# A change to a kernel

A Trainium2 kernel in raw Bass. Each change is traced through the code before it is run; then its result is given, and at the end why.

## The inputs

From the reference program:

~~~python
D_MODEL = 1024
BATCH = 1
SEQ = 1024
DEPTH = 1
DEC_BATCH = 8
DEC_SEQ = 8
PAST_LEN = 4096
PAGE_SIZE = 128
HEAD_DIM = 64
W_A = D_MODEL // 2
W_B = D_MODEL // 4
W_C = D_MODEL // 4
W_MIX = W_A + W_B + W_C
H_A = W_A // HEAD_DIM
KV_A = 2
REP_A = H_A // KV_A
Q_COLS = H_A * HEAD_DIM
KV_COLS = KV_A * HEAD_DIM
L_CMP = 32
SEL_BLOCK = 64
TOP_K = 16
N_LOCAL_FORCED = 2
FORCE_SCORE = 1.0e4
WINDOW = 512
WIN_QBLK = 128
SEL_QBLK = 64
CONV_B = 31
GN_GROUPS = 4
CONV_C = 4
LRU_BLOCKS = 4
LRU_BW = W_C // LRU_BLOCKS
LRU_C = 8.0
NUM_BUCKETS = 32
MAX_DISTANCE = 128
SM_SCALE = HEAD_DIM ** -0.5
EPS = 1e-6
NEG = -1e30
_SIZES = (Q_COLS, KV_COLS, KV_COLS, KV_COLS, KV_COLS, KV_COLS, KV_COLS, 3 * H_A, W_A, 2 * W_B, W_B, W_C, W_C)
D_IN = Q_COLS + 6 * KV_COLS + 3 * H_A + W_A + 3 * W_B + 2 * W_C
kernel_name = 'hymba_nsa_conformer_rglru_step'
~~~

The reference program's inputs, by name, type and shape:

~~~text
x_prompt: float32 [1, 1024, 1024]
x_sample: float32 [8, 8, 1024]
cache_cmp_k: float32 [1, 320, 128, 2, 64]
cache_cmp_v: float32 [1, 320, 128, 2, 64]
cache_sel_k: float32 [1, 320, 128, 2, 64]
cache_sel_v: float32 [1, 320, 128, 2, 64]
cache_win_k: float32 [1, 8, 512, 2, 64]
cache_win_v: float32 [1, 8, 512, 2, 64]
state_conv_b: float32 [1, 8, 30, 256]
state_conv_c: float32 [1, 8, 3, 256]
state_rglru: float32 [1, 8, 256]
page_table: int32 [8, 32]
rel_bias: float32 [32, 8]
g_pre: float32 [1, 1024]
g_post: float32 [1, 1024]
w_in: float32 [1, 1024, 3096]
w_out: float32 [1, 1024, 1024]
w_cmp_k: float32 [1, 32, 64]
w_cmp_v: float32 [1, 32, 64]
conv_b_w: float32 [1, 31, 256]
conv_b_b: float32 [1, 256]
gn_gain: float32 [1, 256]
gn_bias: float32 [1, 256]
w_pw_b: float32 [1, 256, 256]
conv_c_w: float32 [1, 4, 256]
conv_c_b: float32 [1, 256]
w_lru_a: float32 [1, 4, 64, 64]
b_lru_a: float32 [1, 256]
w_lru_x: float32 [1, 4, 64, 64]
b_lru_x: float32 [1, 256]
lru_lambda: float32 [1, 256]
~~~

## The kernel

This version passes the check below. Parts that the changes do not touch are left out, as marked.

~~~python
from contextlib import ExitStack
import numpy as np
import concourse.bass as bass
from concourse import mybir
F32 = mybir.dt.float32
I32 = mybir.dt.int32
ALU = mybir.AluOpType
ACT = mybir.ActivationFunctionType
X = mybir.AxisListType.X
P = 128
D = 1024
T = 1024
NB = 8
DS = 8
S = NB * DS
TOK = T + S
NT = T // P
KD = D // P
HD = 64
G = 2
R = 4
H = G * R
# ... lines 23 to 25 left out
WIN = 512
L_CMP = 32
# ... lines 28 to 31 left out
BUCKETS = 32
MAX_DIST = 128
CB_W = 31
CC_W = 4
EPS = 1e-6
NEG = -1e30
FORCE = 1e4
Q = S
CHUNKS = [(0, 384), (384, 352), (736, 352)]
def columns(widths):
    at, out = 0, {}
# ... lines 43 to 46 left out
GLU_V, GLU_G, XC, ZB, ZC, QT, KC, VC, KS, VS, KW, VW, ZA = 0, 2, 4, 6, 8, 10, 14, 15, 16, 17, 18, 19, 20
# ... lines 48 to 53 left out
NEAR = 4
BIAS_COLS = dict(cmp=NCB, near=L_CMP * NEAR, new=DS, win=WIN)
# ... lines 56 to 62 stand in the diff
    nf = np.maximum(n, 1).astype(np.float32)
    large = half + (np.log(nf / np.float32(half)) / np.float32(np.log(MAX_DIST / half)) * (BUCKETS - half)).astype(np.int32)
    return np.where(n < half, n, np.minimum(large, BUCKETS - 1))
def one_hot_tables():
    p = np.arange(P)
    dist, masked = [], []
# ... lines 69 to 71 left out
    for t in range(DS):
# ... lines 73 to 79 left out
        d = (WIN + t - (WIN // P * p[None, :] + np.arange(WIN // P)[:, None])).ravel()
        dist.append(d), masked.append((d < 0) | (d >= WIN))
# ... lines 82 to 92 stand in the diff
    def put(name, v):
        a, n = CST_AT[name]
# ... lines 95 to 105 left out
    b2, g, t, r = row // Q, row // 32 % G, row // R % DS, row % R
# ... lines 107 to 113 left out
def program(nc, dram, outs, scratch):
    with ExitStack() as ctx:
        def sb(name, shape, dt=F32):
            return ctx.enter_context(nc.sbuf_tensor(name, shape, dt))
        def sem(name):
            return ctx.enter_context(nc.semaphore(name))
        sizes = dict(stage=2 * 2048, wcmp=2048, ring=2 * D, xT=KD * TOK, proj=NPROJ * TOK)
        at, total = {}, 0
# ... lines 122 to 124 left out
        MAIN = sb("main", [P, total])
        def main(name, n=None, off=0):
            a = at[name] + off
            return MAIN[:, a:a + (sizes[name] - off if n is None else n)]
        FREE = at["proj"] + 6 * TOK
        stage = main("stage").rearrange("p (h n) -> p h n", h=2)
        wcmp = main("wcmp")
        ring = main("ring").rearrange("p (s n) -> p s n", s=2)
        xT = main("xT").rearrange("p (k t) -> p k t", k=KD)
# ... lines 134 to 142 stand in the diff
            a, n = CST_AT[name]
            return cst[:, a:a + n]
# ... lines 145 to 147 left out
        ident = c_("ident")
        pages = sb("pages", [P, NB], I32)
# ... lines 150 to 155 stand in the diff
        dec_bias = sb("dec_bias", [P, NBIAS])
        kcn = sb("kcn", [P, NB, P])
        vcn = sb("vcn", [P, NB, P])
        half = sb("half", [P, 2, P])
        ext_b = sb("ext_b", [P, 2, NB, CB_W - 1 + DS])
        ext_c = sb("ext_c", [P, 2, NB, CC_W - 1 + DS])
        h0 = sb("h0", [P, 2, NB])
# ... lines 163 to 166 left out
        w_gate = late[:, 1088:1088 + KD * 3 * H].rearrange("p (k c) -> p k c", k=KD)
        ssq = sb("ssq", [P, 9])
        rstd = sb("rstd", [P, 9])
        spl = sb("spl", [P, 2 * 8])
        cwb = sb("cwb", [P, 2 * 256 + 4 * P])
# ... lines 172 to 175 left out
        def bank(b, n=1):
            return PS[:, 512 * b:512 * (b + n)]
        ld_cst, ld_par, ld_oh, ld_rel, ld_st, ld_pg, ld_wc, ld_wbc, ld_wcmp, ld_wcmp_v = [
# ... lines 179 to 186 stand in the diff
        proj_ps = [sem(f"proj_ps{s}") for s in range(2)]
        proj_sb = [sem(f"proj_sb{s}") for s in range(2)]
        mail = [sem("mail0"), sem("mail1")]
        taken = [sem("taken0"), sem("taken1")]
        glu_sig, u_done, uc_done, conv_done, sq_ready, norm_done = [
            sem(n) for n in ("glu_sig", "u_done", "uc_done", "conv_done", "sq_ready", "norm_done")]
        bz_silu, gates_done, h_done, c_done, scan_in, silu_n = [
            sem(n) for n in ("bz_silu", "gates_done", "h_done", "c_done", "scan_in", "silu_n")]
        a_done, th_done, th_sqrt, mean_sq, rms = [sem(n) for n in ("a_done", "th_done", "th_sqrt", "mean_sq", "rms")]
        var_rt = sem("var_rt")
        st_sb, so_out, out_done = sem("st_sb"), sem("so_out"), sem("out_done")
        scan_done = sem("scan_done")
        gate_done, gates_sb = sem("gate_done"), sem("gates_sb")
        SEM = {}
        def mail_bank(m):
            return bank(6 + m % 2)
        def post(pe, m, last):
            last.then_inc(mail[m % 2], 1)
        def bank_free(eng, m):
            if m >= 2:
# ... lines 207 to 253 stand in the diff
                    pool.wait_ge(k_compressed, 1)
                    pool.dma_start(wcmp, dram["w_cmp_v"].to_broadcast([P, L_CMP * HD])).then_inc(ld_wcmp_v, 16)
                for h in range(2):
                    if n >= 1:
                        pool.wait_ge(stage_free[h], n)
# ... lines 259 to 275 stand in the diff
                act.activation(rstd[0:rows, n:n + 1], rstd[0:rows, n:n + 1], ACT.Sqrt).then_inc(rms, 1)
            for n in range(9):
                rows = P if n < NT else S
                act.wait_ge(ld_x[n], 16)
                act.drain()
# ... lines 281 to 309 stand in the diff
            act.drain()
            if step == 0:
                for c in range(2):
                    act.activation(proj[:, GLU_G + c, :], proj[:, GLU_G + c, :], ACT.Sigmoid).then_inc(glu_sig, 1)
            if step == 1:
                for c in range(2):
                    act.activation(proj[:, ZB + c, :], proj[:, ZB + c, :], ACT.Silu)
            if step == 2:
# ... lines 318 to 335 stand in the diff
            act.wait_ge(ld_par, 16)
            act.activation(spl[:, 0:2], p_("lam", 0, 2), ACT.Abs)
            act.drain()
            act.activation(spl[:, 2:4], spl[:, 0:2], ACT.Exp, scale=-1.0).then_inc(a_done, 1)
        def act_softplus_log(act):
            act.wait_ge(th_done, 1)
            act.activation(spl[:, 6:8], spl[:, 4:6], ACT.Ln).then_inc(a_done, 1)
# ... lines 343 to 351 left out
        def act_decay(act, step):
            for c in range(2):
                if step == 0:
                    act.wait_ge(scan_in, c + 1)
                    act.activation(i_gate[c], r_gate(c), ACT.Tanh, scale=spl[:, 10 + c:11 + c]).then_inc(a_done, 1)
                    act.drain()
                    act.activation(r_gate(c), r_gate(c), ACT.Exp, scale=spl[:, 12 + c:13 + c]).then_inc(a_done, 1)
                else:
                    act.wait_ge(th_done, c + 2)
                    act.activation(i_gate[c], i_gate[c], ACT.Sqrt).then_inc(th_sqrt, 1)
# ... lines 362 to 373 left out
        def act_last_states(act):
            posted(act, M_H)
            act.activation(so[0:1 + NB, 4, :], mail_bank(M_H)[0:1 + NB, 0:256], ACT.Copy).then_inc(taken[M_H % 2], 1)
            act.wait_ge(taken[M_H % 2], M_H // 2 + 1)
            act.drain().then_inc(st_sb, 1)
        def act_branch_gates(act):
            for j, (t0, n) in enumerate(CHUNKS):
                posted(act, M_G + j)
                act.activation(gates_t[0:3 * H, t0:t0 + n], mail_bank(M_G + j)[0:3 * H, 0:n], ACT.Sigmoid).then_inc(taken[(M_G + j) % 2], 1)
                act.wait_ge(taken[(M_G + j) % 2], (M_G + j) // 2 + 1)
                act.drain().then_inc(gates_sb, 1)
        def act_turn_gates(act):
            posted(act, M_GT)
            act.activation(gate_n[:, :, :], mail_bank(M_GT)[:, 0:NT * 3 * H].rearrange("p (n c) -> p n c", n=NT), ACT.Copy)
            act.activation(gate_t[:, :], mail_bank(M_GT)[0:S, NT * 3 * H:(NT + 1) * 3 * H], ACT.Copy)
            act.drain()
            act.drain().then_inc(taken[M_GT % 2], 1)
            act.drain().then_inc(gate_done, 1)
        conv = [proj[:, GLU_G + c, :] for c in range(2)]
        uu = [proj[:, GLU_V + c, :] for c in range(2)]
# ... lines 394 to 417 stand in the diff
                dve.wait_ge(sq_done, n + 1)
                dve.tensor_scalar(rstd[0:rows, n:n + 1], ssq[0:rows, n:n + 1], 1.0 / D, EPS, ALU.mult, ALU.add).then_inc(mean_sq, 1)
            def scale(n):
                rows = P if n < NT else S
# ... lines 422 to 424 left out
                dve.tensor_scalar(xn[0:rows, n, :], xn[0:rows, n, :], rstd[0:rows, n:n + 1], None, ALU.mult).then_inc(x_scaled, 1)
            def evac(n):
                w = P if n < NT else S
# ... lines 428 to 434 stand in the diff
                if n < 9:
# ... lines 436 to 438 left out
                if n >= 2:
# ... lines 440 to 462 stand in the diff
            dve.drain()
            for c in range(2):
                dve.tensor_copy(ext_b[:, c, :, CB_W - 1:], uu[c][:, T:].rearrange("p (b t) -> p b t", b=NB))
            dve.drain()
# ... lines 467 to 473 stand in the diff
        def taps(dve, dst, src, ext, width, w, b):
# ... lines 475 to 486 left out
        def dve_conv_c(dve):
            for c in range(2):
                taps(dve, uc[c], proj[:, XC + c, :], ext_c[:, c], CC_W, lambda k: p_("conv_c_w", c * CC_W + k), p_("conv_c_b", c))
            dve.drain()
            dve.drain().then_inc(uc_done, 1)
# ... lines 492 to 516 left out
        def dve_decay(dve):
            dve.wait_ge(gates_done, 1)
            for c in range(2):
                dve.tensor_tensor(uc[c], uc[c], i_gate[c], ALU.mult).then_inc(scan_in, 1)
# ... lines 521 to 526 stand in the diff
                dve.scalar_tensor_tensor(th, sq, 1.0, th, ALU.add, ALU.mult)
                dve.drain().then_inc(th_done, 1)
        def dve_scan(dve):
            for c in range(2):
                a, th, iu = r_gate(c), i_gate[c], uc[c]
# ... lines 532 to 536 left out
                dve.tensor_tensor(starts(iu), starts(iu), h0[:, c, :], ALU.add)
# ... lines 538 to 547 stand in the diff
                m = M_MEAN + k
                posted(dve, m)
                y = conv[c][:, t0:t0 + n]
                dve.tensor_tensor(y, y, mail_bank(m)[:, 0:n], ALU.subtract).then_inc(taken[m % 2], 1)
                dve.wait_ge(taken[m % 2], m // 2 + 1)
# ... lines 553 to 567 left out
        def dve_pointwise(dve):
            dve.wait_ge(bz_silu, 1)
            for k, (c, t0, n) in enumerate(CC):
                m = M_PW + k
# ... lines 572 to 638 stand in the diff
            for k, (c, t0, n) in enumerate(CC + CC):
                m = M_GATE + k
                bank_free(pe, m)
                post(pe, m, pe.matmul(mail_bank(m)[:, 0:n], (w_a if k < 6 else w_x)[:, c, :], uc[c][:, t0:t0 + n], start=True, stop=True))
# ... lines 643 to 662 left out
        def pe_last_states(pe):
            pe.wait_ge(h_done, 2)
            m = M_H
            bank_free(pe, m)
            for c in range(2):
                last = pe.transpose(mail_bank(m)[0:1 + NB, c * P:(c + 1) * P], i_gate[c][:, T - 1::DS], ident)
            post(pe, m, last)
# ... lines 670 to 683 left out
        def carve(a, n):
            return MAIN[:, a:a + n]
# ... lines 686 to 697 left out
        gap, lsum, wgt = carve(a1 + 7232, 32), carve(a1 + 7264, 16), carve(a1 + 7280, 32)
# ... lines 699 to 705 stand in the diff
        NEW = PAST
# ... lines 707 to 745 left out
        for n in names:
            assert n not in SEM
            SEM[n] = sem(n)
        kd_ld, vd_ld, kw_ld, vw_ld, dp_sb, dv = [[sem(f"{n}{b}") for b in range(2)] for n in
                                                               "kd_ld vd_ld kw_ld vw_ld dp_sb dv".split()]
        nat_sb = [sem("nat_sb0"), sem("nat_sb1")]
# ... lines 752 to 758 stand in the diff
                w = P if n < NT else S
# ... lines 760 to 863 left out
        def act_prompt_exp(act):
            act.wait_ge(SEM["cmp_max"], 1)
            act.activation(sc, sc, ACT.Exp).then_inc(SEM["cmp_exp"], 1)
# ... lines 867 to 897 left out
        def dve_decode_queries(dve):
# ... lines 899 to 901 left out
            for g in range(G):
                rows = slice(g * HD, (g + 1) * HD)
# ... lines 904 to 907 left out
        def dve_new_values(dve):
            wait_projections(dve, 10)
# ... lines 910 to 918 stand in the diff
            bank_free(pe, M_TG)
# ... lines 920 to 954 left out
        def act_decode_exp(act):
            act.wait_ge(SEM["dc_sub"], 1)
            act.activation(scd, scd, ACT.Exp).then_inc(SEM["dc_exp"], 1)
# ... lines 958 to 1259 left out
            def turn(k):
                for g in range(G):
                    pe.wait_ge(SEM["p_sb"], 2 * k + g + 1)
                    if k >= 1:
                        pe.wait_ge(SEM["t_sb"], 2 * (k - 1) + g + 1)
                    for e in range(width(k) // P):
                        last = pe.transpose(bank(4 + g)[:, e * P:(e + 1) * P], prob[:, k % 2, g, e * P:(e + 1) * P], ident)
                    last.then_inc(SEM["t_ps"], 1)
# ... lines 1268 to 1313 left out
        NC = PAST // 512
# ... lines 1315 to 1585 left out
        N_NAT = 16 + 2 * NB
# ... lines 1587 to 1595 stand in the diff
            sp.wait_ge(out_done, 16 * 3)
            sp.wait_ge(so_out, 16 * N_SO)
# ... lines 1598 to 1605 left out
        @block.scalar
# ... lines 1607 to 1644 stand in the diff
            act_prompt_turn(act)
            act_branch_a_gates(act, 2, 4)
            act_pairs(act)
            act_decode(act)
# ... lines 1649 to 1678 stand in the diff
            dve_pairs_prepare(dve)
# ... lines 1680 to 1682 left out
            dve_output(dve)
# ... lines 1684 to 1708 stand in the diff
            pe_prompt_turn(pe)
# ... lines 1710 to 1730 left out
    w_tiles = np.stack([k_major(w_in[:, c]).reshape(P, KD * P) for c in tiles])
    rows = np.concatenate([pair(0, r) for r in range(R)] + [np.arange(512, 1024)])
# ... lines 1733 to 1746 left out
               wk=np.tile(i["w_cmp_k"][0].T, (2, 1)), wv=np.tile(i["w_cmp_v"][0].T, (2, 1)))
# ... lines 1748 to 1754 left out
        "w_tiles": w_tiles,
# ... lines 1756 to 1771 left out
_OUTS = [(1, T, D), (NB, DS, D)] + [_KV_P, _KV_S] * 4 + [_WIN_P, _WIN_S] * 2 \
# ... lines 1773 to 1777 left out
    arrays, dram = {}, {}
# ... lines 1779 to 1781 left out
        dram[name] = nc.dram_tensor(f"in_{name}_dram", a.shape, mybir.dt.from_np(a.dtype), kind="ExternalInput").ap()
    outs = [nc.dram_tensor(f"out_{n}_dram", shape, F32, kind="ExternalOutput").ap() for n, shape in enumerate(_OUTS)]
    strip = nc.dram_tensor("bias_strip", (H, P, SKEW), F32, kind="Internal").ap()
# ... lines 1785 to 1788 left out
~~~

## The check

Each version is built for the chip and then run in the instruction-level simulator with its race detector on. The run must end, and the outputs must be finite and agree with the reference within bounds. A version can fail by a data race, a semaphore race, a deadlock, NaN or inf, wrong values, a read of memory that it has not written, or a refusal by the build. The simulator fills memory that was never written with NaN and refuses most reads of bytes that still belong to an earlier tile.

## Change 1, to the kernel above

~~~diff
--- before.py
+++ after.py
@@ -56,7 +56,11 @@
 OH_DEC = 8 * P
 SKEW = 3 * P
 BIAS_AT, NBIAS = columns(BIAS_COLS)
-NOH = OH_DEC + DS * NBIAS + SKEW
+OH_STRIP = OH_DEC
+OH_MASK = OH_STRIP + SKEW
+OH_TOK = OH_MASK + NBIAS
+OH_BIAS = OH_TOK + P
+NOH = OH_BIAS + 2 * NBIAS
 def bucket(dist):
     n = np.maximum(np.asarray(dist), 0)
     half = BUCKETS // 2
@@ -82,11 +86,20 @@
     strip = 2 * P - 1 - np.arange(SKEW)
     dist.append(strip), masked.append(strip < 0)
     dist, masked = np.concatenate(dist), np.concatenate(masked)
-    oh = np.zeros((BUCKETS + 1, dist.size), np.float32)
+    oh = np.zeros((BUCKETS, dist.size), np.float32)
     oh[bucket(dist), np.arange(dist.size)] = 1.0
-    oh[:BUCKETS, masked] = 0.0
-    oh[BUCKETS, masked] = 1.0
-    return oh
+    oh[:, masked] = 0.0
+    o = np.zeros((P, NOH), np.float32)
+    dec = slice(OH_DEC, OH_DEC + DS * NBIAS)
+    for at, cols in ((0, slice(0, OH_DEC)), (OH_STRIP, slice(OH_DEC + DS * NBIAS, None))):
+        n = masked[cols].size
+        o[:BUCKETS, at:at + n] = oh[:, cols]
+        o[BUCKETS, at:at + n] = masked[cols]
+    o[:DS, OH_MASK:OH_MASK + NBIAS] = masked[dec].reshape(DS, NBIAS)
+    o[:DS, OH_TOK:OH_TOK + P] = np.where(np.arange(P)[None, :] % 32 // R == np.arange(DS)[:, None], NEG, 0.0)
+    tok = oh[:, dec].reshape(BUCKETS, 2, 4, NBIAS).transpose(2, 0, 1, 3)
+    o[:, OH_BIAS:] = tok.reshape(P, 2 * NBIAS)
+    return o
 def constant_pack():
     c = np.zeros((P, NCST), np.float32)
     p = np.arange(P)[:, None]
@@ -134,9 +147,9 @@
         proj_flat = main("proj")
         proj = proj_flat.rearrange("p (c t) -> p c t", c=NPROJ)
         xn = main("proj", 9 * D).rearrange("p (n d) -> p n d", n=9)
-        oh = main("proj", NOH, 9 * D)[0:BUCKETS + 1, :]
+        oh = main("proj", NOH, 9 * D)
         states = main("proj", 4 * 256, 9 * D + NOH)
-        tok_tab = main("proj", DS * P, 10 * D + NOH)[0:BUCKETS + 1, :].rearrange("p (t q) -> p t q", t=DS)
+        tok_tab = main("proj", 2 * P, 10 * D + NOH).rearrange("p (v q) -> p v q", v=2)
         cst = sb("cst", [P, NCST])
         par = sb("par", [P, NPAR])
         def c_(name):
@@ -150,6 +163,7 @@
         row16 = sb("row16", [P, NB], I32)
         row8 = sb("row8", [P, NB, 2], I32)
         tab = sb("tab", [P, H])
+        tab4 = sb("tab4", [P, H])
         rel = sb("rel", [P, 2 * H])
         diag = sb("diag", [P, H + 1, 2 * P])
         cbias = sb("cbias", [P, H, 60])
@@ -179,8 +193,8 @@
             sem(n) for n in ("ld_cst", "ld_par", "ld_oh", "ld_rel", "ld_st", "ld_pg", "ld_wc", "ld_wbc", "ld_wcmp", "ld_wcmp_v")]
         ld_x = [sem(f"ld_x{n}") for n in range(9)]
         w_ld = [sem(f"w_ld{s}") for s in range(2)]
-        sq_done, x_scaled, x_turned, xt_done, tab_done, oh_used = [
-            sem(n) for n in ("sq_done", "x_scaled", "x_turned", "xt_done", "tab_done", "oh_used")]
+        sq_done, x_scaled, x_turned, xt_done, tab_done, pads_done = [
+            sem(n) for n in ("sq_done", "x_scaled", "x_turned", "xt_done", "tab_done", "pads_done")]
         startup_evac, strip_out, strip_in = sem("startup_evac"), sem("strip_out"), sem("strip_in")
         rows_ready, stage_ld, stage_free = sem("rows_ready"), [sem("stage_ld0"), sem("stage_ld1")], [sem("stage_free0"), sem("stage_free1")]
         k_compressed = sem("k_compressed")
@@ -207,47 +221,54 @@
                 eng.wait_ge(taken[m % 2], m // 2)
         def posted(eng, m):
             eng.wait_ge(mail[m % 2], m // 2 + 1)
-        counts = dict(ST=2, G=3, GT=1, GATE=12, MEAN=6, VAR=6, H=1, PW=6, KT=2, VC=1, PC=4, TG=1, DC=1, IMP=1, DPT=1, MASK=1, VN=2)
+        counts = dict(TB=2, DB=2, STC=1, GATE=12, G=3, GT=1, H=1, STB=1, MEAN=6, VAR=6, PW=6, KT=2, VC=1, PC=4, TG=1, DC=1, IMP=1, DPT=1, MASK=1, VN=2)
         first, total_mail = columns(counts)
-        M_ST, M_G, M_GT, M_GATE, M_MEAN, M_VAR, M_H, M_PW, M_KT, M_VC, M_PC, M_TG, M_DC, M_IMP, M_DPT, M_MASK, M_VN = [first[n][0] for n in counts]
+        (M_TB, M_DB, M_STC, M_GATE, M_G, M_GT, M_H, M_STB, M_MEAN, M_VAR, M_PW,
+         M_KT, M_VC, M_PC, M_TG, M_DC, M_IMP, M_DPT, M_MASK, M_VN) = [first[n][0] for n in counts]
+        PORDER = [2, 0, 1, 3, 4, 5, 6, 7, 8, 9, 10, 11]
         CC = [(c, t0, n) for c in range(2) for t0, n in CHUNKS]
         block = ctx.enter_context(nc.Block())
         def sp_startup(sp):
             sp.dma_start(cst[:, :], dram["constants"]).then_inc(ld_cst, 16)
-            for n in range(NT):
+            for n in range(3):
+                sp.dma_start(xn[:, n, :], dram["x_prompt"][n * P:(n + 1) * P, :]).then_inc(ld_x[n], 16)
+            for s in range(2):
+                sp.dma_start(ring[:, s, :], dram["w_tiles"][2 * PORDER[0] + s]).then_inc(w_ld[s], 16)
+            for n in range(3, NT):
                 sp.dma_start(xn[:, n, :], dram["x_prompt"][n * P:(n + 1) * P, :]).then_inc(ld_x[n], 16)
             sp.dma_start(xn[0:S, 8, :], dram["x_sample"]).then_inc(ld_x[8], 16)
-            for s in range(2):
-                sp.dma_start(ring[:, s, :], dram["w_tiles"][s]).then_inc(w_ld[s], 16)
-            sp.wait_ge(startup_evac, 5)
+        def sp_strip(sp):
+            sp.wait_ge(startup_evac, 4)
             sp.dma_start(scratch["strip"], strip[0:H, :].rearrange("h (o c) -> h o c", o=1).to_broadcast([H, P, SKEW])).then_inc(strip_out, 16)
+        def sp_skew(sp):
             sp.wait_ge(strip_out, 16)
             sp.dma_start(diag[:, 1:, :], scratch["skewed"]).then_inc(strip_in, 16)
         def sp_project(sp, a, b):
-            with sp.Fori(a, b) as i:
+            for n in range(a, b):
                 for s in range(2):
-                    sp.wait_ge(proj_ps[s], i)
-                    sp.dma_start(ring[:, s, :], dram["w_tiles"][bass.ds(i * 2 + s, 1)].rearrange("a p n -> (a p) n")).then_inc(w_ld[s], 16)
+                    sp.wait_ge(proj_ps[s], n)
+                    sp.dma_start(ring[:, s, :], dram["w_tiles"][2 * PORDER[n] + s]).then_inc(w_ld[s], 16)
         def sp_states(sp):
             sp.dma_start(outs[15][0, :, 0:CB_W - 1 - DS, :], dram["state_conv_b"][:, DS:, :]).then_inc(out_done, 16)
             sp.wait_ge(st_sb, 1)
-            sp.dma_start(outs[14][0, 0], so[0:CB_W - 1, 0, :]).then_inc(so_out, 16)
-            sp.dma_start(outs[15][0, :, CB_W - 1 - DS:, :], so[0:S, 1, :]).then_inc(so_out, 16)
-            sp.wait_ge(st_sb, 2)
             sp.dma_start(outs[16][0, 0], so[0:3, 2, :]).then_inc(so_out, 16)
             for b in range(NB):
                 sp.dma_start(outs[17][0, b], so[b * DS + DS - 3:(b + 1) * DS, 3, :]).then_inc(so_out, 16)
-            sp.wait_ge(st_sb, 3)
+            sp.wait_ge(st_sb, 2)
             sp.dma_start(outs[18][0], so[0:1, 4, :]).then_inc(so_out, 16)
             sp.dma_start(outs[19][0], so[1:1 + NB, 4, :]).then_inc(so_out, 16)
+            sp.wait_ge(st_sb, 3)
+            sp.dma_start(outs[14][0, 0], so[0:CB_W - 1, 0, :]).then_inc(so_out, 16)
+            sp.dma_start(outs[15][0, :, CB_W - 1 - DS:, :], so[0:S, 1, :]).then_inc(so_out, 16)
         strip = late[:, 0:SKEW]
         gates_t = proj[:, 18, :]
         so = proj_flat[0:S, 22 * TOK:22 * TOK + 5 * 256].rearrange("p (a c) -> p a c", a=5)
         def pool_startup(pool):
             pool.memset(cbias[:, :, 0:24], 0.0)
-            pool.memset(cbias[:, :, 32:60], NEG).then_inc(tab_done, 1)
+            pool.memset(cbias[:, :, 32:60], NEG).then_inc(pads_done, 1)
         def pool_compress(pool):
             pool.wait_ge(rows_ready, 1)
+            pool.wait_ge(ld_x[8], 16)
             for n in range(2 * NB):
                 src = dram["cmp_k"] if n < NB else dram["cmp_v"]
                 if n == NB:
@@ -259,17 +280,20 @@
                     pool.indirect_dma_start(stage[:, h, :], None, src,
                                             bass.IndirectOffsetOnAxis(row8[:, n % NB, h:h + 1], 0)).then_inc(stage_ld[h], 16)
         def act_startup(act):
-            act.dma_start(rel[0:BUCKETS, 0:H], dram["rel_bias"]).then_inc(ld_rel, 16)
-            act.dma_start(rel[0:BUCKETS, H:2 * H], dram["rel_bias"][BUCKETS - 1:BUCKETS, :].to_broadcast([BUCKETS, H])).then_inc(ld_rel, 16)
+            for u in range(4):
+                act.dma_start(rel[u * BUCKETS:(u + 1) * BUCKETS, 0:H], dram["rel_bias"]).then_inc(ld_rel, 16)
+            act.dma_start(rel[:, H:2 * H], dram["rel_bias"][BUCKETS - 1:BUCKETS, :].to_broadcast([P, H])).then_inc(ld_rel, 16)
             act.dma_start(pages[:, :], dram["pages"]).then_inc(ld_pg, 16)
             act.dma_start(par[:, :], dram["parameters"]).then_inc(ld_par, 16)
-            act.dma_start(oh, dram["one_hot"]).then_inc(ld_oh, 16)
-            act.dma_start(wcmp, dram["w_cmp_k"].to_broadcast([P, L_CMP * HD])).then_inc(ld_wcmp, 16)
-            act.dma_start(states[0:120, 0:512].rearrange("p (a c) -> p a c", a=2), dram["state_conv_b"].rearrange("(a b) t c -> (b t) a c", a=2)).then_inc(ld_st, 16)
-            act.dma_start(states[0:24, 512:768], dram["state_conv_c"]).then_inc(ld_st, 16)
-            act.dma_start(states[0:NB, 768:1024], dram["state_rglru"]).then_inc(ld_st, 16)
-            act.dma_start(w_gate[:, :, :], dram["w_gate"]).then_inc(ld_wc, 16)
-            act.dma_start(cwb[:, :], dram["w_small"]).then_inc(ld_wbc, 16)
+            def loads():
+                act.dma_start(oh[:, OH_BIAS:], dram["one_hot"][:, OH_BIAS:]).then_inc(ld_oh, 16)
+                act.dma_start(oh[0:BUCKETS + 1, 0:OH_BIAS], dram["one_hot"][0:BUCKETS + 1, 0:OH_BIAS]).then_inc(ld_oh, 16)
+                act.dma_start(states[0:120, 0:512].rearrange("p (a c) -> p a c", a=2), dram["state_conv_b"].rearrange("(a b) t c -> (b t) a c", a=2)).then_inc(ld_st, 16)
+                act.dma_start(states[0:24, 512:768], dram["state_conv_c"]).then_inc(ld_st, 16)
+                act.dma_start(states[0:NB, 768:1024], dram["state_rglru"]).then_inc(ld_st, 16)
+                act.dma_start(wcmp, dram["w_cmp_k"].to_broadcast([P, L_CMP * HD])).then_inc(ld_wcmp, 16)
+                act.dma_start(cwb[:, :], dram["w_small"]).then_inc(ld_wbc, 16)
+                act.dma_start(w_gate[:, :, :], dram["w_gate"]).then_inc(ld_wc, 16)
             def root(n):
                 rows = P if n < NT else S
                 act.wait_ge(mean_sq, n + 1)
@@ -281,29 +305,38 @@
                 act.activation(late[0:rows, 0:D], xn[0:rows, n, :], ACT.Square, accum_out=ssq[0:rows, n:n + 1]).then_inc(sq_done, 1)
                 if n >= 1:
                     root(n - 1)
+                if n == 4:
+                    loads()
             root(8)
-            act.wait_ge(oh_used, 1)
-            act.wait_ge(tab_done, 2)
-            act.activation(cbias[:, :, 24:32], bank(6)[:, 448:512].rearrange("p (x h) -> p h x", h=H), ACT.Copy).then_inc(startup_evac, 1)
-            act.activation(dec_bias[:, 0:NBIAS - WIN], bank(4)[:, 0:NBIAS - WIN], ACT.Copy).then_inc(startup_evac, 1)
-            act.activation(dec_bias[:, NBIAS - WIN:], bank(5), ACT.Copy).then_inc(startup_evac, 1)
-            act.activation(h0[:, :, :], bank(6)[:, 432:448].rearrange("p (c b) -> p c b", c=2), ACT.Copy).then_inc(startup_evac, 1)
+        def act_tables(act):
+            posted(act, M_TB)
+            act.wait_ge(pads_done, 1)
             act.wait_ge(sq_done, 9)
-            act.activation(strip[0:H, :], bank(6)[0:H, 0:SKEW], ACT.Copy, scale=-1.0).then_inc(startup_evac, 1)
-            act.activation(ext_c[:, :, :, 0:CC_W - 1], bank(6)[:, 384:432].rearrange("p (c b t) -> p c b t", c=2, b=NB), ACT.Copy).then_inc(startup_evac, 1)
-            for c in range(2):
-                last = act.activation(ext_b[:, c, :, 0:CB_W - 1],
-                                      bank(7)[:, 240 * c:240 * (c + 1)].rearrange("p (b t) -> p b t", b=NB), ACT.Copy)
-            last.then_inc(startup_evac, 1)
-            for s in range(2):
-                act.activation(spl[:, 14 + s:15 + s], c_("page4"), ACT.Copy).then_inc(proj_sb[s], 1)
+            b = mail_bank(M_TB)
+            act.activation(strip[0:H, :], b[0:H, 0:SKEW], ACT.Copy, scale=-1.0).then_inc(startup_evac, 1)
+            act.activation(cbias[:, :, 24:32], b[:, 448:512].rearrange("p (x h) -> p h x", h=H), ACT.Copy).then_inc(startup_evac, 1)
+            act.activation(h0[:, :, :], b[:, 432:448].rearrange("p (c b) -> p c b", c=2), ACT.Copy).then_inc(startup_evac, 1)
+            act.activation(ext_c[:, :, :, 0:CC_W - 1], b[:, 384:432].rearrange("p (c b t) -> p c b t", c=2, b=NB), ACT.Copy).then_inc(startup_evac, 1)
+            act.wait_ge(startup_evac, 4)
+            act.drain().then_inc(taken[M_TB % 2], 1)
+            posted(act, M_TB + 1)
+            b = mail_bank(M_TB + 1)
+            act.activation(ext_b[:, 0, :, 0:CB_W - 1], b[:, 0:240].rearrange("p (b t) -> p b t", b=NB), ACT.Copy).then_inc(startup_evac, 1)
+            act.activation(ext_b[:, 1, :, 0:CB_W - 1], b[:, 240:480].rearrange("p (b t) -> p b t", b=NB), ACT.Copy).then_inc(startup_evac, 1)
+            act.wait_ge(startup_evac, 6)
+            act.drain().then_inc(taken[(M_TB + 1) % 2], 1)
+            posted(act, M_DB)
+            act.activation(dec_bias[:, 0:NBIAS - WIN], mail_bank(M_DB)[:, 0:NBIAS - WIN], ACT.Copy).then_inc(taken[M_DB % 2], 1)
+            posted(act, M_DB + 1)
+            act.activation(dec_bias[:, NBIAS - WIN:], mail_bank(M_DB + 1), ACT.Copy).then_inc(taken[(M_DB + 1) % 2], 1)
         def act_project(act, a, b):
-            with act.Fori(a, b) as i:
+            n0, n1 = CHUNKS[0][1], CHUNKS[1][1]
+            for n in range(a, b):
                 for s in range(2):
-                    act.wait_ge(proj_ps[s], i + 1)
-                    n0, n1 = CHUNKS[0][1], CHUNKS[1][1]
-                    act.activation(proj_flat[:, bass.ds(i * 2 * TOK + s * TOK, n0)], bank(3 * s)[:, 0:n0], ACT.Copy)
-                    act.activation(proj_flat[:, bass.ds(i * 2 * TOK + (s * TOK + n0), 2 * n1)].rearrange("p (c n) -> p c n", c=2),
+                    o = proj[:, 2 * PORDER[n] + s, :]
+                    act.wait_ge(proj_ps[s], n + 1)
+                    act.activation(o[:, 0:n0], bank(3 * s)[:, 0:n0], ACT.Copy)
+                    act.activation(o[:, n0:].rearrange("p (c n) -> p c n", c=2),
                                    bank(3 * s + 1, 2).rearrange("p (c n) -> p c n", c=2)[:, :, 0:n1], ACT.Copy)
                     act.drain().then_inc(proj_sb[s], 1)
         def act_bc_inputs(act, step):
@@ -318,18 +351,12 @@
                 for c in range(2):
                     act.activation(proj[:, ZC + c, :], proj[:, ZC + c, :], ACT.Silu)
                 act.drain().then_inc(bz_silu, 1)
-        def act_states(act):
-            posted(act, M_ST)
-            act.activation(so[0:CB_W - 1, 0, :], mail_bank(M_ST)[0:CB_W - 1, 0:256], ACT.Copy)
-            act.activation(so[0:S, 1, :], mail_bank(M_ST)[0:S, 256:512], ACT.Copy)
+        def act_states(act, m, a, rows):
+            posted(act, m)
+            act.activation(so[0:rows, a, :], mail_bank(m)[0:rows, 0:256], ACT.Copy)
+            act.activation(so[0:S, a + 1, :], mail_bank(m)[0:S, 256:512], ACT.Copy)
             act.drain()
-            act.drain().then_inc(taken[0], 1)
-            act.drain().then_inc(st_sb, 1)
-            posted(act, M_ST + 1)
-            act.activation(so[0:3, 2, :], mail_bank(M_ST + 1)[0:3, 0:256], ACT.Copy)
-            act.activation(so[0:S, 3, :], mail_bank(M_ST + 1)[0:S, 256:512], ACT.Copy)
-            act.drain()
-            act.drain().then_inc(taken[1], 1)
+            act.drain().then_inc(taken[m % 2], 1)
             act.drain().then_inc(st_sb, 1)
         r_gate = lambda c: proj[:, XC + c, :]
         def act_softplus(act):
@@ -394,24 +421,28 @@
         uc = [proj[:, 16 + c, :] for c in range(2)]
         i_gate = [proj[:, 19 + c, :] for c in range(2)]
         scr2 = [proj[:, 21, :], scr]
-        def dve_startup(dve):
-            dve.wait_ge(ld_rel, 32)
-            dve.memset(tab[BUCKETS:BUCKETS + 1, :], NEG)
-            dve.tensor_tensor(tab[0:BUCKETS, :], rel[0:BUCKETS, 0:H], rel[0:BUCKETS, H:2 * H], ALU.subtract)
-            dve.memset(tok_tab, 0.0)
-            dve.drain()
-            for t in range(DS):
-                for b2 in range(2):
-                    dve.tensor_copy(tok_tab[:, t, b2 * Q:(b2 + 1) * Q].rearrange("p (g t r) -> p g t r", g=G, r=R)[:, :, t, :],
-                                    tab[0:BUCKETS + 1, :].rearrange("p (g r) -> p g r", g=G))
+        def dve_rows(dve):
+            dve.wait_ge(ld_pg, 16)
             dve.wait_ge(ld_cst, 16)
-            dve.drain().then_inc(tab_done, 1)
-            dve.wait_ge(ld_pg, 16)
             dve.tensor_scalar(row16[:, :], pages[:, :], 4.0, c_("page4"), ALU.mult, ALU.add)
             dve.drain()
             for h in range(2):
                 last = dve.tensor_scalar(row8[:, :, h], row16[:, :], 2.0, float(h), ALU.mult, ALU.add)
             last.then_inc(rows_ready, 1)
+        def dve_tables(dve):
+            dve.wait_ge(ld_rel, 80)
+            dve.memset(tab[BUCKETS:BUCKETS + 1, :], NEG)
+            dve.tensor_tensor(tab[0:BUCKETS, :], rel[0:BUCKETS, 0:H], rel[0:BUCKETS, H:2 * H], ALU.subtract)
+            dve.tensor_tensor(tab4[:, :], rel[:, 0:H], rel[:, H:2 * H], ALU.subtract)
+            dve.memset(tok_tab, 0.0)
+            dve.drain()
+            for t in range(DS):
+                u = slice(t % 4 * BUCKETS, (t % 4 + 1) * BUCKETS)
+                for b2 in range(2):
+                    dve.tensor_copy(tok_tab[u, t // 4, b2 * Q:(b2 + 1) * Q].rearrange("p (g t r) -> p g t r", g=G, r=R)[:, :, t, :],
+                                    tab4[u, :].rearrange("p (g r) -> p g r", g=G))
+            dve.drain().then_inc(tab_done, 1)
+        def dve_startup(dve):
             dve.wait_ge(ld_par, 16)
             def square(n):
                 rows = P if n < NT else S
@@ -428,7 +459,7 @@
                 for h in range(2):
                     m = 2 * n + h
                     dve.wait_ge(x_turned, m + 1)
-                    src = bank(m % 4).rearrange("p (k t) -> p k t", k=4)[:, :, 0:w]
+                    src = bank(6 + m % 2).rearrange("p (k t) -> p k t", k=4)[:, :, 0:w]
                     g = p_("g_pre", 4 * h, 4).rearrange("p (k o) -> p k o", o=1).to_broadcast([P, 4, w])
                     dve.tensor_tensor(xT[:, 4 * h:4 * h + 4, n * P:n * P + w], src, g, ALU.mult).then_inc(xt_done, 1)
             for n in range(11):
@@ -440,23 +471,27 @@
                     evac(n - 2)
         def dve_compress(dve, v, b0, b1):
             dst = vcn if v else kcn
-            dve.wait_ge(ld_wcmp_v if v else ld_wcmp, 16)
             w = wcmp.rearrange("p (j d) -> p j d", j=L_CMP)
-            with dve.Fori(b0, b1) as b:
+            for b in range(b0, b1):
+                if b == 0:
+                    dve.wait_ge(ld_wcmp_v if v else ld_wcmp, 16)
                 for h in range(2):
-                    dve.wait_ge(stage_ld[h], 16 * b + 16 * (NB * v + 1))
+                    dve.wait_ge(stage_ld[h], 16 * (b + NB * v + 1))
                     for g in range(G):
                         rows = stage[:, h, :].rearrange("p (j g d) -> p j g d", j=16, g=G)[:, :, g, :]
                         dve.tensor_tensor(rows, rows, w[:, 16 * h:16 * h + 16, :], ALU.mult)
                     dve.drain()
-                    dve.tensor_reduce(half[:, h, :], stage[:, h, :].rearrange("p (j c) -> p c j", j=16), X, ALU.add).then_inc(stage_free[h], 1)
-                dve.drain()
-                dve.tensor_tensor(dst[:, bass.ds(b, 1), :].rearrange("p o c -> p (o c)"), half[:, 0, :], half[:, 1, :], ALU.add)
+                    for n in (1024, 512, 256):
+                        dve.tensor_tensor(stage[:, h, 0:n], stage[:, h, 0:n], stage[:, h, n:2 * n], ALU.add)
+                        dve.drain()
+                    dve.tensor_tensor(half[:, h, :], stage[:, h, 0:P], stage[:, h, P:2 * P], ALU.add).then_inc(stage_free[h], 1)
+                dve.drain()
+                dve.tensor_tensor(dst[:, b, :], half[:, 0, :], half[:, 1, :], ALU.add)
                 dve.drain()
             if b1 == NB:
                 dve.drain().then_inc(k_compressed, 1)
         def dve_u(dve):
-            dve.wait_ge(startup_evac, 7)
+            dve.wait_ge(startup_evac, 6)
             for c in range(2):
                 dve.wait_ge(glu_sig, c + 1)
                 dve.tensor_tensor(uu[c], uu[c], proj[:, GLU_G + c, :], ALU.mult)
@@ -467,7 +502,8 @@
             dve.drain().then_inc(u_done, 1)
         def dve_xc(dve):
             for s in range(2):
-                dve.wait_ge(proj_sb[s], 1 + 3)
+                dve.wait_ge(proj_sb[s], PORDER.index(2) + 1)
+            dve.wait_ge(startup_evac, 4)
             for c in range(2):
                 dve.tensor_copy(ext_c[:, c, :, CC_W - 1:], proj[:, XC + c, T:].rearrange("p (b t) -> p b t", b=NB))
             dve.drain()
@@ -521,6 +557,7 @@
             for c in range(2):
                 a, th, iu = r_gate(c), i_gate[c], uc[c]
                 dve.wait_ge(a_done, 2 + 2 * (c + 1))
+                dve.wait_ge(strip_out, 16)
                 sq = scr
                 dve.tensor_tensor(sq, a, a, ALU.mult)
                 dve.drain()
@@ -538,10 +575,11 @@
                 dve.memset(starts(a), 0.0)
                 dve.drain()
                 dve.tensor_tensor_scan(th, a, iu, 0.0, ALU.mult, ALU.add).then_inc(h_done, 1)
-                dve.drain()
-                if c == 0:
-                    dve.wait_ge(bz_silu, 1)
-                dve.tensor_tensor(proj[:, ZC + c, :], proj[:, ZC + c, :], th, ALU.mult)
+        def dve_scan_gated(dve):
+            dve.wait_ge(bz_silu, 1)
+            dve.wait_ge(h_done, 2)
+            for c in range(2):
+                dve.tensor_tensor(proj[:, ZC + c, :], proj[:, ZC + c, :], i_gate[c], ALU.mult)
             dve.drain().then_inc(scan_done, 1)
         def dve_mean(dve):
             for k, (c, t0, n) in enumerate(CC):
@@ -572,67 +610,97 @@
                 posted(dve, m)
                 z = proj[:, ZB + c, t0:t0 + n]
                 dve.tensor_tensor(z, z, mail_bank(m)[:, 0:n], ALU.mult).then_inc(taken[m % 2], 1)
-        TABLES_AT = 5
         def pe_tables(pe):
-            pe.wait_ge(ld_oh, 16)
-            pe.wait_ge(tab_done, 2)
+            pe.wait_ge(ld_oh, 32)
+            pe.wait_ge(tab_done, 1)
+            pe.wait_ge(ld_st, 48)
+            pe.wait_ge(xt_done, 18)
             K = BUCKETS + 1
+            b = mail_bank(M_TB)
+            pe.matmul(b[0:H, 0:SKEW], tab[0:K, :], oh[0:K, OH_STRIP:OH_STRIP + SKEW], start=True, stop=True)
             for n in range(8):
-                pe.matmul(bank(6)[:, 448 + n * H:448 + (n + 1) * H], oh[:, n * P:(n + 1) * P], tab[0:K, :], start=True, stop=True)
-            for first, n, b in ((0, NBIAS - WIN, 4), (NBIAS - WIN, WIN, 5)):
-                for t in range(DS):
-                    a = OH_DEC + t * NBIAS + first
-                    pe.matmul(bank(b)[:, 0:n], tok_tab[:, t, :], oh[:, a:a + n], start=(t == 0), stop=(t == DS - 1))
-            pe.matmul(bank(6)[0:H, 0:SKEW], tab[0:K, :], oh[:, NOH - SKEW:], start=True, stop=True)
-            pe.wait_ge(ld_st, 48)
+                pe.matmul(b[:, 448 + n * H:448 + (n + 1) * H], oh[0:K, n * P:(n + 1) * P], tab[0:K, :], start=True, stop=True)
             for c in range(2):
-                cols = slice(c * P, (c + 1) * P)
-                pe.transpose(bank(6)[:, 384 + 24 * c:408 + 24 * c], states[0:24, 512 + c * P:512 + (c + 1) * P], ident[0:24, 0:24])
-                pe.transpose(bank(6)[:, 432 + NB * c:440 + NB * c], states[0:NB, 768 + c * P:768 + (c + 1) * P], ident[0:NB, 0:NB])
+                pe.transpose(b[:, 384 + 24 * c:408 + 24 * c], states[0:24, 512 + c * P:512 + (c + 1) * P], ident[0:24, 0:24])
+                last = pe.transpose(b[:, 432 + NB * c:440 + NB * c], states[0:NB, 768 + c * P:768 + (c + 1) * P], ident[0:NB, 0:NB])
+            post(pe, M_TB, last)
+            b = mail_bank(M_TB + 1)
+            for c in range(2):
                 for a in range(2):
-                    last = pe.transpose(bank(7)[:, 240 * c + 120 * a:240 * c + 120 * (a + 1)],
+                    last = pe.transpose(b[:, 240 * c + 120 * a:240 * c + 120 * (a + 1)],
                                         states[0:120, 256 * a + c * P:256 * a + (c + 1) * P], ident[0:120, 0:120])
-            last.then_inc(oh_used, 1)
+            post(pe, M_TB + 1, last)
+            for m, first, n in ((M_DB, 0, NBIAS - WIN), (M_DB + 1, NBIAS - WIN, WIN)):
+                bank_free(pe, m)
+                b = mail_bank(m)[:, 0:n]
+                pe.matmul(b, oh[0:DS, OH_TOK:OH_TOK + P], oh[0:DS, OH_MASK + first:OH_MASK + first + n], start=True, stop=False)
+                for v in range(2):
+                    a = OH_BIAS + v * NBIAS + first
+                    last = pe.matmul(b, tok_tab[:, v, :], oh[:, a:a + n], start=False, stop=(v == 1))
+                post(pe, m, last)
         def pe_startup(pe):
             pe.wait_ge(ld_cst, 16)
-            for n in range(9):
-                if n == TABLES_AT:
-                    pe_tables(pe)
+            def turn(n):
                 pe.wait_ge(x_scaled, n + 1)
                 rows = P if n < NT else S
                 for h in range(2):
                     m = 2 * n + h
-                    if m >= 4:
-                        pe.wait_ge(xt_done, m - 3)
+                    if m >= 2:
+                        pe.wait_ge(xt_done, m - 1)
                     for k in range(4):
                         kk = 4 * h + k
-                        last = pe.transpose(bank(m % 4)[:, k * P:k * P + rows], xn[0:rows, n, kk * P:(kk + 1) * P], ident[0:rows, 0:rows])
+                        last = pe.transpose(bank(6 + m % 2)[:, k * P:k * P + rows], xn[0:rows, n, kk * P:(kk + 1) * P], ident[0:rows, 0:rows])
                     last.then_inc(x_turned, 1)
-            pe.wait_ge(xt_done, 18)
+            def chunk(s, j):
+                t0, n = CHUNKS[j]
+                pe.wait_ge(xt_done, 2 * ((t0 + n - 1) // P) + 2)
+                pe.wait_ge(w_ld[s], 16)
+                for k in range(KD):
+                    last = pe.matmul(bank(3 * s + j)[:, 0:n], ring[:, s, k * P:(k + 1) * P], xT[:, k, t0:t0 + n], start=(k == 0), stop=(k == KD - 1))
+                if j == 2:
+                    last.then_inc(proj_ps[s], 1)
+            for n in range(3):
+                turn(n)
+            chunk(0, 0)
+            turn(3)
+            chunk(1, 0)
+            turn(4)
+            turn(5)
+            chunk(0, 1)
+            turn(6)
+            chunk(1, 1)
+            turn(7)
+            turn(8)
+            chunk(0, 2)
+            chunk(1, 2)
         def pe_project(pe, a, b):
-            with pe.Fori(a, b) as i:
+            for n in range(a, b):
                 for s in range(2):
-                    pe.wait_ge(w_ld[s], i * 16 + 16)
-                    pe.wait_ge(proj_sb[s], i + 1)
-                    for j, (t0, n) in enumerate(CHUNKS):
+                    pe.wait_ge(w_ld[s], 16 * (n + 1))
+                    pe.wait_ge(proj_sb[s], n)
+                    for j, (t0, w) in enumerate(CHUNKS):
                         for k in range(KD):
-                            last = pe.matmul(bank(3 * s + j)[:, 0:n], ring[:, s, k * P:(k + 1) * P],
-                                             xT[:, k, t0:t0 + n], start=(k == 0), stop=(k == KD - 1))
+                            last = pe.matmul(bank(3 * s + j)[:, 0:w], ring[:, s, k * P:(k + 1) * P],
+                                             xT[:, k, t0:t0 + w], start=(k == 0), stop=(k == KD - 1))
                     last.then_inc(proj_ps[s], 1)
-        def pe_states(pe):
-            pe.wait_ge(startup_evac, 7)
-            pe.wait_ge(u_done, 1)
-            b = mail_bank(M_ST)
-            for c in range(2):
-                pe.transpose(b[0:CB_W - 1, c * P:(c + 1) * P], uu[c][:, T - CB_W + 1:T], ident)
-                last = pe.transpose(b[0:S, 256 + c * P:256 + (c + 1) * P], uu[c][:, T:], ident)
-            post(pe, M_ST, last)
-            b = mail_bank(M_ST + 1)
+        def pe_states_c(pe):
+            for s in range(2):
+                pe.wait_ge(proj_sb[s], PORDER.index(2) + 1)
+            b = mail_bank(M_STC)
+            bank_free(pe, M_STC)
             for c in range(2):
                 x = proj[:, XC + c, :]
                 pe.transpose(b[0:3, c * P:(c + 1) * P], x[:, T - 3:T], ident)
                 last = pe.transpose(b[0:S, 256 + c * P:256 + (c + 1) * P], x[:, T:], ident)
-            post(pe, M_ST + 1, last)
+            post(pe, M_STC, last)
+        def pe_states_b(pe):
+            pe.wait_ge(u_done, 1)
+            b = mail_bank(M_STB)
+            bank_free(pe, M_STB)
+            for c in range(2):
+                pe.transpose(b[0:CB_W - 1, c * P:(c + 1) * P], uu[c][:, T - CB_W + 1:T], ident)
+                last = pe.transpose(b[0:S, 256 + c * P:256 + (c + 1) * P], uu[c][:, T:], ident)
+            post(pe, M_STB, last)
         def pe_gates(pe):
             pe.wait_ge(ld_wbc, 16)
             pe.wait_ge(uc_done, 1)
@@ -699,7 +767,7 @@
         vct = carve(a1 + 7312, P)
         ocmp = carve(a1 + 7440, R * P)
         assert a1 + 7952 <= FREE
-        sc = carve(0, 2048)
+        sc = carve(at["proj"], 2048)
         kd = carve(0, 2 * PAST).rearrange("p (b n) -> p b n", b=2)
         vd = carve(X0, 2 * PAST).rearrange("p (b n) -> p b n", b=2)
         selectors = main("wcmp", 4 * 3 * P)
@@ -752,7 +820,7 @@
         xo_ld, y_st = [sem(f"xo_ld{b}") for b in range(3)], [sem(f"y_st{b}") for b in range(3)]
         def wait_projections(eng, i=NPROJ // 2):
             for s in range(2):
-                eng.wait_ge(proj_sb[s], 1 + i)
+                eng.wait_ge(proj_sb[s], i)
         def pe_natural(pe):
             wait_projections(pe)
             for n in range(9):
@@ -910,9 +978,9 @@
             for k, c in enumerate((VS, VW)):
                 dve.tensor_copy(vnt.rearrange("p (b k t) -> p b k t", b=NB, k=2)[:, :, k, :], proj[:, c, T:].rearrange("p (b t) -> p b t", b=NB))
             dve.drain().then_inc(SEM["vnt_ready"], 1)
-        def act_selectors(act):
-            act.wait_ge(k_compressed, 2)
-            act.dma_start(selectors, dram["selectors"]).then_inc(SEM["ld_sel"], 16)
+        def sp_selectors(sp):
+            sp.wait_ge(k_compressed, 2)
+            sp.dma_start(selectors, dram["selectors"]).then_inc(SEM["ld_sel"], 16)
         def pe_decode_cmp(pe):
             pe.wait_ge(SEM["ld_sel"], 16)
             pe.wait_ge(gate_done, 1)
@@ -1587,9 +1655,14 @@
         @block.sync
         def _(sp):
             sp_startup(sp)
-            sp_project(sp, 1, 9)
+            sp_project(sp, 1, 2)
+            sp_strip(sp)
+            sp_project(sp, 2, 3)
+            sp_skew(sp)
+            sp_project(sp, 3, 9)
             sp_states(sp)
             sp_project(sp, 9, 12)
+            sp_selectors(sp)
             sp_natural(sp)
             sp_decode(sp)
             sp_output(sp)
@@ -1607,38 +1680,41 @@
         def _(act):
             act_startup(act)
             act_softplus(act)
-            act_project(act, 0, 2)
-            act_bc_inputs(act, 0)
             act_softplus_log(act)
-            act_project(act, 2, 4)
-            act_states(act)
-            act_branch_gates(act)
-            act_turn_gates(act)
-            act_bc_inputs(act, 1)
-            act_project(act, 4, 5)
+            act_project(act, 0, 1)
+            act_tables(act)
+            act_project(act, 1, 2)
+            act_states(act, M_STC, 2, 3)
             act_gates(act)
             act_decay(act, 0)
+            act_decay(act, 1)
+            act_project(act, 2, 3)
+            act_bc_inputs(act, 0)
+            act_branch_gates(act)
+            act_project(act, 3, 4)
+            act_turn_gates(act)
+            act_last_states(act)
+            act_bc_inputs(act, 1)
+            act_states(act, M_STB, 0, CB_W - 1)
+            act_project(act, 4, 5)
             act_bc_inputs(act, 2)
-            act_project(act, 5, 6)
-            act_decay(act, 1)
-            act_project(act, 6, 7)
+            act_project(act, 5, 7)
             act_squares(act)
             act_project(act, 7, 8)
             act_var(act)
+            act.wait_ge(scan_done, 1)
+            act_project(act, 8, 9)
             act_swish(act)
-            act_last_states(act)
-            act.wait_ge(scan_done, 1)
-            act_project(act, 8, 10)
+            act_project(act, 9, 10)
             act_decode_keys(act)
             act_prompt_values(act)
-            act_prompt_exp(act)
-            act_selectors(act)
             act.wait_ge(SEM["bc_done"], 1)
             act_project(act, 10, 11)
-            act_decode_exp(act)
+            act_prompt_exp(act)
             act_branch_a_gates(act, 0, 2)
             act.wait_ge(so_out, 16 * N_SO)
             act_project(act, 11, 12)
+            act_decode_exp(act)
             act_decode_turn(act)
             act_masks(act)
             natural(act, 0)
@@ -1649,30 +1725,36 @@
             act_output(act)
         @block.vector
         def _(dve):
+            dve_rows(dve)
             dve_startup(dve)
+            dve_tables(dve)
             dve_softplus(dve)
-            dve_compress(dve, 0, 0, NB)
+            dve_compress(dve, 0, 0, 1)
+            dve_xc(dve)
+            dve_conv_c(dve)
+            dve_softplus_end(dve)
+            dve_compress(dve, 0, 1, 3)
+            dve_decay(dve)
+            dve_scan(dve)
+            dve_compress(dve, 0, 3, 5)
             dve_u(dve)
             dve_conv_b(dve, 0)
-            dve_softplus_end(dve)
-            dve_xc(dve)
-            dve_conv_c(dve)
             dve_conv_b(dve, 1)
-            dve_decay(dve)
-            dve_compress(dve, 1, 0, 1)
-            dve_scan(dve)
-            dve_compress(dve, 1, 1, 3)
+            dve_scan_gated(dve)
+            dve_compress(dve, 0, 5, 7)
             dve_mean(dve)
-            dve_compress(dve, 1, 3, 5)
+            dve_compress(dve, 0, 7, NB)
+            dve_compress(dve, 1, 0, 2)
             dve_var(dve)
-            dve_compress(dve, 1, 5, 6)
+            dve_prompt_blocks(dve)
+            dve_compress(dve, 1, 2, 3)
             dve_pointwise(dve)
             dve.drain().then_inc(SEM["bc_done"], 1)
-            dve_prompt_blocks(dve)
-            dve_compress(dve, 1, 6, NB)
+            dve_compress(dve, 1, 3, 5)
             dve_prompt_cmp(dve)
             dve_decode_queries(dve)
             dve_prompt_norm(dve)
+            dve_compress(dve, 1, 5, NB)
             dve_decode_cmp(dve)
             dve_select(dve)
             dve_new_values(dve)
@@ -1684,25 +1766,26 @@
         @block.tensor
         def _(pe):
             pe_startup(pe)
-            pe_project(pe, 0, 4)
-            pe_states(pe)
+            pe_tables(pe)
+            pe_project(pe, 1, 2)
+            pe_states_c(pe)
+            pe_gates(pe)
+            pe_project(pe, 2, 3)
             pe_branch_gates(pe)
+            pe_project(pe, 3, 4)
             pe_turn_gates(pe)
-            pe_project(pe, 4, 5)
-            pe_gates(pe)
-            pe_project(pe, 5, 7)
+            pe_last_states(pe)
+            pe_states_b(pe)
+            pe_project(pe, 4, 7)
             pe_mean(pe)
             pe_project(pe, 7, 8)
             pe_var(pe)
-            pe_last_states(pe)
-            pe_project(pe, 8, 9)
+            pe_project(pe, 8, 10)
             pe_pointwise(pe)
-            pe_project(pe, 9, 10)
             pe_decode_keys(pe)
             pe_prompt_blocks(pe)
-            pe_project(pe, 10, 11)
+            pe_project(pe, 10, 12)
             pe_decode_cmp(pe)
-            pe_project(pe, 11, 12)
             pe_importance(pe)
             pe_masks(pe)
             pe_natural(pe)
~~~

### Trace

1. Inventory, in diff order.
- Constants: `NOH` is laid out as the first `8 * P` columns, strip, mask, token rows and bias. `one_hot_tables` returns [128, NOH].
- `oh` and `tok_tab` change shape inside `proj`. `tab4` is new, 32 B per partition.
- Semaphores: `oh_used` goes and `pads_done` comes.
- Mail numbering is new, with `PORDER`. Tables move to mail banks 6 and 7.
- Loads are reordered, and `Fori` loops are unrolled.
- `proj_sb` loses its seed increment. Startup evacuation counts go from 7 to 6.
- The states are split into STC and STB.
- `dve_compress` uses halving adds. `scan_gated` is split off.
- `sc` moves to `at["proj"]`, and `selectors` loads on SP.
- The orders of SP, ACT, DVE and PE change.

2. Table contents. The decode part is token-major, so `reshape(BUCKETS, 2, 4, NBIAS)` gives t = 4v + u. `transpose(2,0,1,3)` puts row u*32 + bucket and column v*NBIAS. `tok_tab[u, t // 4, ...]` with u from t % 4 selects that row and column. The token row is NEG where `arange(P) % 32 // R` equals t, and the selector table prints `row // R % DS`, the same number. The mask matmul therefore adds NEG once for masked columns, whose bucket entries are zero. Values match the former sum.

3. Which `oh` bytes are loaded? `oh[:, OH_BIAS:]` loads for all rows, and rows 0 to 32 load for the rest. Reads are `oh[0:K]` with K = 33, `oh[0:DS]`, and full rows only from OH_BIAS. Two DMAs give 32, and PE waits 32. `rel` gets five DMAs and the wait is 80. All are covered.

4. Regions in `proj`. `states` starts at 9D+NOH and takes 1024, so it ends at 10D+NOH, where `tok_tab` begins. Tile 0 evacuates to `proj[4..5]`, columns 4352 to 6527, inside the old `xn` (0 to 9215). Its `proj_ps` increment follows `turn(8)`, so every transpose is complete, since PE completes matmuls in order. Tiles 1, 2 and 3 go to 0-2175, 2176-4351 and 6528-8703. Only tile 4 (8704-10879) reaches `oh`; ACT has by then taken the M_DB mails, so the table matmuls are over.

5. Startup on PE. `chunk(0,0)` waits for xt_done ≥ 2*(383//128)+2 = 6, met by turns 0 to 2. `chunk(0,1)` needs 2*(735//128)+2 = 12, turns 0 to 5, already issued. `chunk(0,2)` needs 18. Transpose m waits for xt_done ≥ m-1, which frees bank 6+m%2. DVE evacuates n-2 in iteration n, waiting for `x_turned` of those rows, and the chunks in front of a turn need only earlier evacuations and `w_ld`. No cycle forms. The chunks use banks 0 to 5, apart from the transposes.

6. Bank 6 and 7 hand-over. `pe_tables` waits for xt_done 18 before TB. Numbers: TB 0-1, DB 2-3, STC 4, GATE 5-16, G 17-19, GT 20, H 21, STB 22, MEAN 23-28, VAR 29-34, PW 35-40, KT 41. Mail 2 waits taken[0] ≥ 1, given after the four evacuations. Mail 4 waits taken[0] ≥ 2, given by DB. Mail 17 needs taken[1] ≥ 8, the eight odd mails 1 to 15. `act_last_states` waits taken[1] ≥ 11, the odd mails up to 21. PE posts in this numeric order.

7. Does removal of the seed shift any wait? PE project n waits `proj_sb >= n`, ACT raises it to n after tile n-1, and SP refills after proj_ps ≥ n. `wait_projections` drops its 1 as well. `dve_xc` and `pe_states_c` wait for index(2)+1 = 1, the XC tile. Consistent.

8. Buffers with new lifetimes. XC becomes `r_gate`. ACT receives STC before `act_gates`, and gate matmuls wait for `uc_done`, so both readers of XC have finished. `strip` is in `late[:, 0:SKEW]`; `dve_decay` writes `scr` and now waits `strip_out` 16. The definition of `scr` and the body of `taps` are not printed. `w_gate` starts at column 1088 of `late`, beyond the squares' 1024 columns.

9. Startup readers. `startup_evac` 4 covers `ext_c` and `h0`, waited in `dve_xc`; 6 covers `ext_b`, waited in `dve_u`. `dec_bias` evacuations raise `taken`, and PE waits for these at mails 4 and 5 before anything later it posts. `pads_done` concerns columns disjoint from 24:32 of `cbias`.

10. Compression. 2048 columns are 16 blocks of 128. Adds of 1024, 512 and 256 leave two blocks, summed into `half`, with drains between. The Trainium skill's Vector engine page warns that a same-engine read after write needs more than the pipeline flush; here explicit `dve.drain()` calls stand between dependent steps. `stage_free` is on the last reader. For b=2, v=1 the load wait is 16*11, and pool issues that gather as number 10. The v=1, b=0 call waits `ld_wcmp_v`.

11. Middle wait order. ACT: TB/DB, tile 1, STC, gates, decay, tile 2, G, tile 3, GT, H, STB. PE: tables, tile 1, STC, gates, tile 2, G, tile 3, GT, H, STB. DVE raises `uc_done`, then decay, scan (`h_done` 2), and `u_done`. `glu_sig` comes from tile 2, and PE matmuls tile 2 before G. ACT reaches `bz_silu` after tile 4 without waiting for `scan_gated`. SP gets its strip count before tile 2's refill.

12. H moved from after VAR to before MEAN. `i_gate` is read by PE for H and by `dve_scan_gated`. ACT receives H long before tile 9 overwrites `proj[19]`, and waits `scan_done` before tile 8, which overwrites `uc`. State rows: `st_sb` 1 is C, 2 is LRU, 3 is B, and SP's order matches; the `so_out` DMAs remain 13.

13. Late order. `prompt_exp` on ACT waits for `cmp_max`, from DVE after `bc_done`. Could PE be stuck? PE tile 11 needs proj_sb 11, given by ACT's tile 10 before `prompt_exp`. `ld_sel` needs `k_compressed` 2, given after `prompt_norm`, which precedes `dve_decode_cmp`. ACT meets `decode_exp` only after tile 11, and PE does tile 11 before `pe_decode_cmp`. No cycle in the printed waits.

14. `sc` now occupies `proj` 0 to 2047, inside `proj[0..1]`, the old `uu`. PE's STB read finished before. `prompt_cmp` follows `bc_done`. Stage therefore stays free for compress(1,5,NB), which now follows `prompt_norm`. Could `kd`, carved from 0, land on stage early? It also covers `selectors`, themselves loaded after `k_compressed` 2; the load's wait is not printed. The carve starts (`a1`) and `dve_prompt_blocks`, now run before pointwise while `conv` is live, are not printed either.

15. Weighing. No printed line gives a fault; counts, parities and table algebra agree. The riskiest new access is `sc` over `proj[0..1]` together with compression continuing in `stage`; the `uu` side closes by `posted` on STB and `bc_done`, while overlap with hidden carves remains the doubt. The version is expected to pass, with a data race as the likeliest alternative.

Verdict before the run: it passes the check (chance of passing: 69 in 100).

### Result

The version passed the check. It also gave the right result on a Trainium2 chip.

## Why change 1 passed

A near version failed with a data race:

~~~text
RaceCondition: Single-core race (core 0)
WRITE(main) without proper synchronization with prior op WRITE(main) that updates stage_ld0 to 224, but this WRITE only waited on stage_ld0 >= 208. The prior op is SDMA packets on SWDGE queue 0 (qPoolDynamic) engines 0,1,2,3,4,5,6,7,8,9,10,11,12,13,14,15 (#27 on engine 0).
Prior Instruction I-348 :  PL DMACopy out=[dt.float32@main_set:[[43008, 128], [1, 2048]]] in=[dt.float32@in_cmp_v_dram_set:[[2048, 2560], [1, 2048]], dt.int32@row8_set+10:[[16, 128], [1, 1]], R[Pool_last_index_346]] queue=qPoolDynamic mode=Copy oob_is_err=True cce_op=AluOpType.bypass single_packet=False ant_dge_precooked=False  update:S[stage_ld0]+=16
[cut]
~~~

From that version to this one:

~~~diff
--- before.py
+++ after.py
@@ -768,5 +768,5 @@
         ocmp = carve(a1 + 7440, R * P)
         assert a1 + 7952 <= FREE
-        sc = carve(0, 2048)
+        sc = carve(at["proj"], 2048)
         kd = carve(0, 2 * PAST).rearrange("p (b n) -> p b n", b=2)
         vd = carve(X0, 2 * PAST).rearrange("p (b n) -> p b n", b=2)
~~~

The rule comes from the code and the message: memory that Pool's gathers still fill may be reused only once the gathers already permitted to issue are known complete. Before the change, `dve_compress(dve, 1, 6, NB)` preceded `dve_prompt_cmp`, so `sc = carve(0, 2048)` could lie over `stage[:, 0, :]`. The change puts `dve_compress(dve, 1, 5, NB)` after `dve_prompt_cmp` and `dve_prompt_norm`.

The last compression before the scores is `dve_compress(dve, 1, 3, 5)`, whose b = 4 trip waits `16 * (4 + 8 + 1)` = 208. Its `stage_free[0]` increment lets Pool issue the b = 5 gather, which raises `stage_ld0` to 224. The message names exactly that gather: `in_cmp_v`, `row8_set+10` (b = 5, h = 0), 2048 columns at offset 0 of `main`, against a write that had waited only for 208. The cut message does not name the second instruction; likely it is a DVE write of `sc` in `dve_prompt_cmp`.

`sc = carve(at["proj"], 2048)` moves the scores to proj columns 0 to 2047, in `uu`. PE's STB transposes of `uu` are received by ACT before its tile 4, and `dve_prompt_cmp` follows `bc_done` on DVE. On a chip the old address would let a landing gather overwrite scores, or scores overwrite staged rows (not run).

The trace in hindsight. Step 14 decided it: with `sc` in proj, "Stage therefore stays free for compress(1,5,NB)". It did not spell out the gather in flight, with 208 waited and 224 pending.

Step 4 is false in "Only tile 4 (8704-10879) reaches `oh`". `NOH` is 1536 + 3*`NBIAS`, and `NBIAS` exceeds 648, so `oh` runs from 9216 past 12695, and tile 5, from 10880, reaches it too. It is harmless, as ACT evacuates tile 5 later still.

Steps 8 and 14 left `scr`, `taps`, the carve start `a1`, the `kd` load's wait and the body of `dve_prompt_blocks` open as unprinted. The pass shows no race there in the simulator, and the chip run gave right values.

To carry over. When work that refills a DMA staging buffer is moved behind another phase, check each buffer that phase carves over the staging bytes, and compare the last load count waited for with the gathers already permitted to issue.
